# A change to a kernel

A Trainium2 kernel in raw Bass. Each change is traced through the code before it is run; then its result is given, and at the end why.

## The inputs

From the reference program:

~~~python
D_MODEL = 2048
BATCH = 1
SEQ = 256
DEPTH = 1
HEAD_DIM = 64
A_HEADS = 8
A_WIDTH = A_HEADS * HEAD_DIM
CHUNK = 128
B_WIDTH = 768
CONV_WIDTH = 3
DILATION_PATTERNS = ((128, 1), (512, 4), (2048, 16))
C_HEADS_PER_PATTERN = 4
C_HEADS = C_HEADS_PER_PATTERN * len(DILATION_PATTERNS)
C_WIDTH = C_HEADS * HEAD_DIM
D_MIX = A_WIDTH + B_WIDTH + C_WIDTH
PROJ_SIZES = (A_WIDTH, A_WIDTH, B_WIDTH, B_WIDTH, B_WIDTH, C_WIDTH, C_WIDTH, C_WIDTH)
PROJ_SPLITS = tuple(int(s) for s in np.cumsum(PROJ_SIZES)[:-1])
D_IN_PROJ = sum(PROJ_SIZES)
D_FF = 4 * D_MODEL
EPS = 1e-6
GRID_W = 64
MIX_W = D_MODEL
RWKV_W = MIX_W // 2
ATTN_W = MIX_W - RWKV_W
RWKV_HEADS = RWKV_W // HEAD_DIM
ATTN_Q_HEADS = ATTN_W // HEAD_DIM
ATTN_KV_HEADS = 4
KV_GROUPS = ATTN_Q_HEADS // ATTN_KV_HEADS
KV_W = ATTN_KV_HEADS * HEAD_DIM
DECAY_LORA = 96
AAA_LORA = 96
GATE_LORA = 256
GN_EPS = 64e-5
ROPE_THETA = 10000.0
ROPE_AXIS_DIM = HEAD_DIM // 2
Q_BLOCK = 128
NORM_EPS = 1e-6
PEER_HEADS = 8
def setup_inputs(seed=0):
    out = dict(first_inputs(seed))
    for name, value in second_inputs(seed + 1).items():
        if name != "x":
            out[name + "_2"] = value
    return out
def setup_inputs(seed=0):
    import zlib
    import numpy as np
    out = dict(_drawn_inputs(seed))
    spreads = {}
    factors = {'q_norm': 8.0,
     'k_norm': 8.0,
     'mlp_norm': 3.332,
     'w2_2': 6.513,
     'a0_2': 7.324,
     'lnx_w_2': 64.0,
     'lnx_b_2': 64.0,
     'q_norm_w_2': 23.938,
     'k_norm_w_2': 26.242,
     'norm1_w_2': 6.675,
     'norm2_w_2': 64.0,
     'normf_w_2': 7.742,
     'k_k_2': 3.886}
    for name, (base, spread) in spreads.items():
        noise = np.random.default_rng([zlib.crc32(name.encode()), seed]).standard_normal(out[name].shape)
        drawn = base * np.exp(spread * noise) if base else spread * noise
        out[name] = __import__('jax').numpy.asarray(drawn.astype(out[name].dtype))
    for name, factor in factors.items():
        out[name] = (out[name] * factor).astype(out[name].dtype)
    return out
~~~

## The kernel

This version passes the check below. Parts that the changes do not touch are left out, as marked.

~~~python
from contextlib import ExitStack
import numpy as np
import concourse.bass as bass
from concourse import mybir
from concourse.alu_op_type import AluOpType as ALU
F32 = mybir.dt.float32
BF16 = mybir.dt.bfloat16
U32 = mybir.dt.uint32
ACT = mybir.ActivationFunctionType
AX = mybir.AxisListType.X
P = 128
T = 256
D = 2048
KD = D // P
HD = 64
EPS = 1e-6
GN_EPS = 64e-5
HALF = 8
BLK = HALF * P
RAW = 28
RING = 4
DECAY = float(np.exp(-0.5))
NEG = -1e30
LOWEST = -3.0e38
STAGES = [("w_in", 44, 2), ("w_out", 16, 2), ("mlp_in", 64, 2), ("mlp_out", 16, 8),
# ... lines 26 to 33 left out
UNITS = {n: u for n, u, _ in STAGES}
PER = {n: p for n, _, p in STAGES}
FP32_BLOCKS = 88
PARAMS = [("attn_norm", 16), ("mlp_norm", 16), ("norm1", 16), ("norm2", 16), ("normf", 16),
# ... lines 38 to 44 left out
NPAR = _c
def build(nc, A):
    V, S_, PE, G_ = nc.vector, nc.scalar, nc.tensor, nc.gpsimd
    with ExitStack() as ctx:
        def sb(name, words):
            return ctx.enter_context(nc.sbuf_tensor(name, [P, words], F32))
        def sem(name):
            return ctx.enter_context(nc.semaphore(name))
# ... lines 53 to 61 left out
        ps = ctx.enter_context(nc.psum_tensor("ps", [P, 8, 512], F32))
# ... lines 63 to 67 left out
        ident, ones, blockones, iota = (cst[:, i * P:(i + 1) * P] for i in range(4))
        def words(base, n, inner=None, buf=arena):
            v = buf[:, base:base + n]
            return v if inner is None else v.rearrange("p (c t) -> p c t", t=inner)
        def col(name, i=0):
            return par[:, PCOL[name] + i:PCOL[name] + i + 1]
        pT = words(0, 44 * T, T)
        yT = words(11264, 4096, T)
        PR = words(15360, 24 * T, T)
# ... lines 77 to 96 left out
        def by_pattern(v):
            return v.rearrange("p (q g j) -> p q g j", q=2, g=3)
        hid = arena[:, 0:16384].bitcast(BF16).rearrange("p (v c t) -> p v c t", v=2, c=64)
        pT2 = words(0, 42 * T, T)
        R0, K0, V0, WL, AL, GL, Q0, KK0, VV0 = 0, 8, 16, 24, 26, 28, 30, 38, 40
        AQ = words(10752, 4096).rearrange("p (c k v t) -> p c k v t", c=8, k=4, v=2)
        BG = words(14848, 4096).rearrange("p (c k v t) -> p c k v t", c=8, k=4, v=2)
        lw, LL, EE, aa = (words(18944 + 2048 * i, 2048, T) for i in range(4))
        lora = words(27136, 2048)
        WW = words(18944, 2048).rearrange("p (c o t) -> p c o t", c=8, o=2)
        TR = words(20992, 2048).rearrange("p (s c t) -> p s c t", s=2, c=8)
        MT = words(23040, 1024, P)
        Mc = words(24064, 512, HD)
        Yc = words(24576, 512, HD)
        YY = words(25088, 1024, P)
        RS = words(24576, 512, HD)
        idc = words(32672, 64)
        BGt = words(26112, 1024, P)
        UV = words(27136, 1024, P)
        BD = words(28160, 1024, P)
        YS = words(29184, 2048, T)
        PC = words(31232, 32, 4)
# ... lines 119 to 125 left out
        PCM = words(2048, 1024, P, buf=hbuf)
        SP_ = words(3072, 1024, P, buf=hbuf)
# ... lines 128 to 156 left out
        ET = words(0, 768, T, buf=aux)
        OH = words(768, 2048, buf=aux).rearrange("p (s v t n) -> p s v t n", s=4, v=2, t=2)
# ... lines 159 to 184 left out
        Y_WAITS = [(2, 2, 4, 8), (9, 9, 12, 16)]
# ... lines 186 to 191 left out
        bt_ready, bt_copied, vt_ready, vt_copied = sem("bg_transposed"), sem("bg_copied"), sem("v_transposed"), sem("v_copied")
        t_done, nt0, n0_ready, n0_done = sem("level_masked"), sem("inverseT_begun"), sem("inverse_begun"), sem("inverse_begun_copied")
        x_ready, yt_done, yb_done = sem("level_product"), sem("level_factor"), sem("level_factor_diagonal")
        m_mm, mt_mm, mc_done, mt_done, idc_ready = sem("inverse_ready"), sem("inverseT_ready"), sem("inverse_copied"), sem("inverseT_copied"), sem("identities")
        sp_done, r_ready, rs_done, u_ready, u_done = sem("state_decayed"), sem("rhs_ready"), sem("rhs_copied"), sem("u_ready"), sem("u_copied")
        dl_ready, ym_ready, bd_done, yg_done = sem("state_sums"), sem("out_sums"), sem("state_done"), sem("out_copied")
# ... lines 198 to 206 left out
        tp_ready, tp_done, tr0 = sem("triangles_ready"), sem("triangles_masked"), sem("levels_zeroed")
        bd0, pcm_done = sem("state_zeroed"), sem("chunk_decay_spread")
        SITES = ["qk", "kk", "mean", "var", "bonus", "gate", "gqa", "rope"]
        BANKS = {"qk": 6, "kk": 4, "mean": 4, "var": 4, "bonus": 4, "gate": 4, "gqa": 5, "rope": 5}
        SUMS = ["qk", "kk", "mean", "var", "bonus", "gqa"]
        ROOTS = ["qk", "kk", "var", "gqa"]
        def banks_before(site):
            return sum(BANKS[x] for x in SITES[:SITES.index(site)])
        def time_chunk(g):
            return g if g < 4 else 7 - g
        block = ctx.enter_context(nc.Block())
        def stage_done(name):
            return UNIT0[name] + UNITS[name]
        def for_units(e, name, make_part, take_out, first=0, stop=None):
            n, per = UNITS[name], PER[name]
            end = stop or n
            def pair(i, last):
                for r in range(2):
                    for j in range(per):
                        if not (last and per * r + RING + j >= 2 * per):
                            make_part(i, per * r + RING + j, (per * r + j) % RING)
                    take_out(2 * i + r, r)
            with e.Fori(first // 2, end // 2 - 1) as i:
                pair(i, False)
            pair(end // 2 - 1, end == n)
        def lo_part(e, E, name):
            b0, per = BLOCK0[name], PER[name]
            def make(i, k, slot):
                e.wait_ge(hi_done, 2 * per * i + (b0 + k + 1))
                E.tensor_tensor(sv[:, slot, 1], wv[:, slot], sv[:, slot, 0], ALU.subtract).then_inc(lo_done, 1)
            return make
# ... lines 238 to 242 left out
            def load(src, s, slot):
                sp.dma_start(wring[:, slot * BLK:(slot + 1) * BLK], src[s]).then_inc(w_arrived[slot], 16)
# ... lines 245 to 264 left out
        def _(act):
            def hi_part(name):
                b0, per = BLOCK0[name], PER[name]
                def make(i, k, slot):
                    act.wait_ge(w_arrived[slot], (16 * 2 * per // RING) * i + 16 * (FP32_BLOCKS + b0 + k - slot) // RING + 16)
                    if b0 + k >= RING or not isinstance(i, int):
                        act.wait_ge(blk_mm, 2 * per * i + (b0 + k - RING + 1))
                    S_.activation(sv[:, slot, 0], wv[:, slot], ACT.Copy).then_inc(hi_done, 1)
                return make
            def ahead(name):
                for k in range(RING):
                    hi_part(name)(0, k, k)
            def norm(n):
                if n == 0:
                    act.wait_ge(x_in, 16)
                    for j in range(4):
                        S_.activation(scr[:, 4 * j:4 * j + 4], x3[:, 4 * j:4 * j + 4], ACT.Square).then_inc(sq_ready, 1)
                act.wait_ge(m_ready, n + 1)
                S_.activation(n_s, n_m, ACT.Abs_reciprocal_sqrt).then_inc(rt_ready, 1)
                if n in (1, 2, 3):
                    for j in range(4):
                        act.wait_ge(hf_ready, 4 * n + j + 1)
                        S_.activation(h_hi[:, 4 * j:4 * j + 4], scr[:, 4 * j:4 * j + 4], ACT.Copy).then_inc(hhi_ready, 1)
            def split_hi(n, groups):
                for j in range(4):
                    act.wait_ge(y_ready, Y_WAITS[n][j])
                    S_.activation(h_hi[:, 4 * j:4 * j + 4], groups[j], ACT.Copy).then_inc(yhi_ready, 1)
            act.dma_start(words(21504, 1536), A["dmask"]).then_inc(mask_in, 16)
            act.dma_start(words(23040, 1024), A["sgu_w"]).then_inc(sguw_in, 16)
# ... lines 294 to 297 left out
            with act.Fori(0, UNITS["w_in"] // 2) as i:
                for r in range(2):
                    act.wait_ge(f_mm, 4 * i + (2 * r + 2))
                    S_.activation(pT[:, 2 * i + r], ps[:, r, 0:T], ACT.Copy).then_inc(freed, 1)
            ahead("w_out")
            act.wait_ge(freed, 44)
            S_.activation(qk_sq, pT[:, 26:38], ACT.Square).then_inc(sq_heads, 1)
            for tt in range(2):
                act.wait_ge(tr_ready, tt + 1)
                S_.activation(vtok_a[:, tt], ps[:, 2 + tt, :], ACT.Copy).then_inc(tr_freed, 1)
            for tt in range(2):
                act.wait_ge(tr_ready, 3 + tt)
                S_.activation(vtok_c[:, tt, 0:512], ps[:, 4 + 2 * tt, :], ACT.Copy).then_inc(tr_freed, 1)
                S_.activation(vtok_c[:, tt, 512:768], ps[:, 5 + 2 * tt, 0:256], ACT.Copy).then_inc(tr_freed, 1)
            act.wait_ge(hm_ready, 1)
            S_.activation(hsr, hsm, ACT.Abs_reciprocal_sqrt).then_inc(hrt_ready, 1)
# ... lines 314 to 323 left out
            for hd in range(12):
                act.wait_ge(pt_ready, hd + 1)
                if hd >= 2:
                    act.wait_ge(pv_ready, hd - 1)
                S_.activation(PTs[:, hd % 2], ps[:, 2 + hd % 2, 0:384], ACT.Copy).then_inc(pt_copied, 1)
            split_hi(0, [yT[:, 4 * j:4 * j + 4] for j in range(4)])
            for_units(act, "w_out", hi_part("w_out"), lambda u, r: None)
            ahead("mlp_in")
            norm(1)
            def relu(u, r):
                act.wait_ge(blk_mm, 2 * u + (BLOCK0["mlp_in"] + 2))
                act.wait_ge(freed, u + (UNIT0["mlp_in"] - 1))
                S_.activation(rl[:, r], ps[:, r, 0:T], ACT.Relu).then_inc(relu_done, 1)
# ... lines 337 to 345 left out
            def scale_z(u, r):
                act.wait_ge(blk_mm, 2 * u + (BLOCK0["w_in2"] + 2))
                S_.activation(pT2[:, u], ps[:, r, 0:T], ACT.Copy, scale=c0[:, bass.ds(u, 1)]).then_inc(z_scaled, 1)
            S_.preload_act_table(ACT.Copy)
            for_units(act, "w_in2", hi_part("w_in2"), scale_z)
# ... lines 351 to 354 left out
            def root(site, n):
                act.wait_ge(hm_ready, ROOTS.index(site) + 1)
                S_.activation(hr2[:, 0:n], hm2[:, 0:n], ACT.Abs_reciprocal_sqrt).then_inc(hrt_ready, 1)
# ... lines 358 to 360 left out
            for d in range(2):
                if d == 1:
                    act.wait_ge(bd_done, 4)
                    act.wait_ge(yg_done, 4)
                    act.dma_start(lora, A["lora"][1]).then_inc(lora_in, 16)
                for c in range(8):
                    act.wait_ge(zl_ready, 8 * d + c // 2 + 1)
                    S_.activation(lw[:, c], ps[:, c // 2, (c % 2) * T:(c % 2 + 1) * T], ACT.Sigmoid, bias=col("w0", 8 * d + c)).then_inc(zl_used, 1)
                for c in range(8):
                    act.wait_ge(zl_ready, 8 * d + 4 + c // 2 + 1)
                    S_.activation(aa[:, c], ps[:, 4 + c // 2, (c % 2) * T:(c % 2 + 1) * T], ACT.Sigmoid, bias=col("a0", 8 * d + c)).then_inc(zl_used, 1)
                act.wait_ge(L_ready, d + 1)
                S_.activation(EE, lw, ACT.Exp, scale=-DECAY).then_inc(e_ready, 1)
                act.wait_ge(e_ready, 3 * d + 1)
                S_.activation(lw, LL, ACT.Exp, scale=DECAY).then_inc(e_ready, 1)
                act.wait_ge(e_used, d + 1)
                S_.activation(EE, LL, ACT.Exp, scale=-DECAY)
                S_.activation(PC, PC, ACT.Exp, scale=-DECAY).then_inc(e_ready, 1)
                for g in range(4 * d, 4 * d + 4):
                    for j in range(2):
                        act.wait_ge(vt_ready, 2 * g + j + 1)
                        S_.activation(UV[64:128, 4 * j:4 * j + 4], ps[64:128, 6 + j, :].rearrange("p (c t) -> p c t", t=P), ACT.Copy).then_inc(vt_copied, 1)
                    for n, j in ((0, 1), (1, 0)):
                        act.wait_ge(bt_ready, 2 * g + n + 1)
                        S_.activation(BGt[:, 4 * j:4 * j + 4], ps[:, 4 + j, :].rearrange("p (c t) -> p c t", t=P), ACT.Copy).then_inc(bt_copied, 1)
                    for j in range(2):
                        act.wait_ge(n0_ready, 2 * g + j + 1)
                        S_.activation(Mc[:, 4 * j:4 * j + 4], ps[:, j, 0:T].rearrange("p (c t) -> p c t", t=HD), ACT.Copy).then_inc(n0_done, 1)
                    for l in range(5):
                        if l < 4:
                            for j in range(2):
                                act.wait_ge(m_mm, 8 * g + 2 * l + j + 1)
                                S_.activation(Mc[:, 4 * j:4 * j + 4], ps[:, 2 + j, 0:T].rearrange("p (c t) -> p c t", t=HD), ACT.Copy).then_inc(mc_done, 1)
                        for j in range(2):
                            act.wait_ge(mt_mm, 10 * g + 2 * l + j + 1)
                            S_.activation(MT[:, 4 * j:4 * j + 4], ps[:, 4 + j, :].rearrange("p (c t) -> p c t", t=P), ACT.Copy).then_inc(mt_done, 1)
                    for j in range(2):
                        act.wait_ge(r_ready, 2 * g + j + 1)
                        S_.activation(RS[:, 4 * j:4 * j + 4], ps[:, 6 + j, 0:T].rearrange("p (c t) -> p c t", t=HD), ACT.Copy, scale=-1.0).then_inc(rs_done, 1)
            act.wait_ge(yg_done, 8)
            act.wait_ge(bd_done, 8)
            act.dma_start(lora, A["gate_w"]).then_inc(lora_in, 16)
            act.dma_start(words(31264, 640), A["cst_rope"]).then_inc(rope_in, 16)
# ... lines 404 to 409 left out
            act.wait_ge(v2_ready, 1)
            S_.activation(vtok2, ps[:, 7, :].rearrange("p (u n) -> p u n", u=2), ACT.Copy).then_inc(v2_copied, 1)
            def probabilities(pc):
                for m in range(4 * pc, 4 * pc + 4):
                    q, odd = m // 2, m % 2
                    act.wait_ge(g_max, m + 1)
                    S_.activation(PR2[:, m], ps[:, 4 + odd + 2 * (q % 2), 0:T], ACT.Exp, bias=g_negm[:, m:m + 1], accum_out=g_den[:, m:m + 1]).then_inc(g_exp, 1)
            probabilities(0)
            for pc in range(8):
                if pc < 7:
                    probabilities(pc + 1)
                for odd in range(2):
                    act.wait_ge(g_pt, 2 * pc + odd + 1)
                    S_.activation(PT2[:, odd], ps[:, odd, :], ACT.Copy).then_inc(g_ptc, 1)
            split_hi(1, [YS[:, 0:4], YS[:, 4:8], yA[:, 0:4], yA[:, 4:8]])
            act.wait_ge(y_split, 8)
# ... lines 426 to 429 left out
            def copy_q(u, r):
                act.wait_ge(blk_mm, 2 * u + (BLOCK0["w_pq"] + 2))
                S_.activation(qT2[:, u], ps[:, r, 0:T], ACT.Copy).then_inc(freed, 1)
            S_.preload_act_table(ACT.Copy)
            for_units(act, "w_pq", hi_part("w_pq"), copy_q)
            ahead("u_tab")
            for j in range(8):
                act.wait_ge(ks_ready, j + 1)
                S_.activation(s1[:, j // 4, 4 * (j % 4):4 * (j % 4) + 4], ps[:, (2 + j) % 8, :].rearrange("p (h n) -> p h n", n=P), ACT.Copy).then_inc(ks_copied, 1)
            def gelu_raw(u, r):
                act.wait_ge(blk_mm, 2 * u + (BLOCK0["u_tab"] + 2))
                S_.activation(G3[:, u + (P - RAW)], ps[:, r, 0:T], ACT.Gelu).then_inc(freed, 1)
# ... lines 442 to 445 left out
            act.wait_ge(slotsT, 1)
            S_.activation(ET[:, 0:2], ps[:, 2, :].rearrange("p (v t) -> p v t", v=2), ACT.Copy).then_inc(et_done, 1)
            S_.activation(ET[:, 2], ps[:, 3, 0:T], ACT.Copy).then_inc(et_done, 1)
            S_.preload_act_table(ACT.Copy)
            with act.Fori(0, T // 16) as i:
                for r in range(8):
                    act.wait_ge(g_mm, 8 * i + (r + 1))
                    S_.activation(G3[:, 0:P - RAW, bass.ds(16 * i + 2 * r, 2)], ps[:, 2 + r % 4, 0:T].rearrange("p (t e) -> p e t", t=2)[:, 0:P - RAW], ACT.Copy).then_inc(g_out, 1)
            def gelu(u, r):
                act.wait_ge(blk_mm, 2 * u + (BLOCK0["u_tab"] + 2))
                act.wait_ge(hidhi_done, u + (63 - RAW))
                S_.activation(gl[:, r], ps[:, r, 0:T], ACT.Gelu).then_inc(freed, 1)
# ... lines 458 to 467 left out
        def _(pool):
            pool.wait_ge(sguw_in, 16)
            G_.affine_select(out=sguw, in_=sguw, compare_op=ALU.is_ge, fill=0.0, base=0,
                             pattern=[[0, 8], [1, P]], channel_multiplier=-1).then_inc(sguw_ready, 1)
            def squares(n, name):
                u0, b = UNIT0[name], KD * (n - 1)
                pool.wait_ge(hf_ready, 4 * n)
                G_.memset(n_acc, 0.0).then_inc(acc0, 1)
                pool.wait_ge(acc0, n)
                with pool.Fori(0, KD // 2) as i:
                    for r in range(2):
                        pool.wait_ge(freed, 2 * i + (u0 + r + 1))
                        G_.tensor_tensor(n_sq[:, r], x3[:, 2 * i + r], x3[:, 2 * i + r], ALU.mult).then_inc(sq_chunk, 1)
                        pool.wait_ge(sq_chunk, 2 * i + (b + r + 1))
                        if n > 1 or r:
                            pool.wait_ge(acc_done, 2 * i + (b + r))
                        G_.tensor_tensor(n_acc, n_acc, n_sq[:, r], ALU.add).then_inc(acc_done, 1)
            squares(1, "w_out")
            squares(2, "mlp_out")
            for g in range(8):
                d, k = g // 4, time_chunk(g)
                if g:
                    pool.wait_ge(t_done, 12 * g)
                if g % 4 == 0:
                    Q_, GG = (b[:, :, :, 1].rearrange("p c k t -> p (c k) t") for b in (AQ, BG))
                    pool.wait_ge(e_ready, 3 * d + 3)
                    G_.tensor_tensor(Q_, pT2[:, R0:R0 + 8].rearrange("p c (k t) -> p (c k) t", t=64), EE.rearrange("p c (k t) -> p (c k) t", t=64), ALU.mult)
                    pool.wait_ge(kd_ready, d + 1)
                    kd = ksum if d == 0 else LL
                    G_.tensor_tensor(GG, kd.rearrange("p c (k t) -> p (c k) t", t=64), lw.rearrange("p c (k t) -> p (c k) t", t=64), ALU.mult).then_inc(prep2_done, 1)
                    if d == 1:
                        G_.tensor_tensor(ksum, ksum, LL, ALU.add).then_inc(prep2_done, 1)
                    pool.wait_ge(prep2_done, 2 * d + 1)
                    pool.wait_ge(prep_done, d + 1)
                    pool.wait_ge(mask2_in, 16)
                    G_.memset(YY, 0.0)
                    G_.memset(TR, 0.0).then_inc(tr0, 1)
                    G_.memset(BD, 0.0).then_inc(bd0, 1)
                    pool.wait_ge(bd0, d + 1)
                else:
                    pool.wait_ge(bd_done, g)
                G_.tensor_tensor(PCM, PC[:, :, k].unsqueeze(2).to_broadcast([P, 8, P]), blockones.unsqueeze(1).to_broadcast([P, 8, P]), ALU.mult).then_inc(pcm_done, 1)
                pool.wait_ge(pcm_done, g + 1)
                G_.tensor_tensor(SP_, BD, PCM, ALU.mult).then_inc(sp_done, 1)
                for l in range(6):
                    if l == 0:
                        pool.wait_ge(tp_done, g + 1)
                        pool.wait_ge(tr0, d + 1)
                    if l == 2:
                        pool.wait_ge(nt0, g + 1)
                    if l > 2:
                        pool.wait_ge(x_ready, 10 * g + 2 * (l - 2))
                    for odd in range(2):
                        b = HD * odd
                        if l or odd:
                            pool.wait_ge(t_done, 12 * g + 2 * l + odd)
                        else:
                            pool.wait_ge(sp_done, g + 1)
                        G_.tensor_tensor(TR[b:b + HD, l % 2, :, b:b + HD], Tp[b:b + HD], lev[b:b + HD, l].unsqueeze(1).to_broadcast([HD, 8, HD]), ALU.mult).then_inc(t_done, 1)
            pool.wait_ge(t_done, 96)
            squares(3, "w_out2")
            for k in range(RING):
                lo_part(pool, G_, "u_tab")(0, k, k)
            for_units(pool, "u_tab", lo_part(pool, G_, "u_tab"), lambda u, r: None, 0, RAW)
            with pool.Fori(0, T // 16) as i:
                for r in range(8):
                    pool.wait_ge(oh_ready, 8 * i + (r + 1))
                    G_.tensor_tensor(OH[:, r % 4, 1], OH[:, r % 4, 1], ET[:, 2, bass.ds(16 * i + 2 * r, 2)].unsqueeze(2).to_broadcast([P, 2, P]), ALU.mult).then_inc(ohg_ready, 1)
            pool.wait_ge(hid_done, 64 + P - RAW)
            squares(4, "v_tab")
        @block.vector
        def _(v):
            chain = [0]
            def link(ins):
                chain[0] += 1
                ins.then_inc(dve, 1)
                v.wait_ge(dve, chain[0])
            def ahead(name):
                for k in range(RING):
                    lo_part(v, V, name)(0, k, k)
            def rsqrt(y, m, y0, t, last):
                link(V.scalar_tensor_tensor(t, y0, -0.5, y0, ALU.mult, ALU.mult))
                link(V.tensor_tensor(t, t, m, ALU.mult))
                ins = V.scalar_tensor_tensor(y, t, 1.5, y0, ALU.add, ALU.mult)
                link(ins) if last is None else ins.then_inc(last, 1)
            def norm(n, gain):
                v.wait_ge(ms_ready, n + 1)
# ... lines 555 to 566 left out
            def split_lo(n, groups):
                for j in range(4):
                    v.wait_ge(yhi_ready, 4 * n + j + 1)
                    V.tensor_tensor(h_lo[:, 4 * j:4 * j + 4], groups[j], h_hi[:, 4 * j:4 * j + 4], ALU.subtract).then_inc(y_split, 1)
            def add_to_x(name):
                def take(u, r):
                    v.wait_ge(blk_mm, PER[name] * u + (BLOCK0[name] + PER[name]))
                    V.tensor_tensor(x3[:, u], x3[:, u], ps[:, r, 0:T], ALU.add).then_inc(freed, 1)
                return take
# ... lines 576 to 624 left out
            link(V.tensor_tensor(a_M, a_M, lse[:, :, 2], ALU.max))
            V.tensor_tensor(by_pattern(a_e), lse, a_M.unsqueeze(2).to_broadcast([P, 2, 3, 4]), ALU.subtract).then_inc(lse_ready, 1)
            link(V.reciprocal(a_den, a_den))
            v.wait_ge(alpha_ready, 1)
# ... lines 629 to 648 left out
            def square(u, r):
                v.wait_ge(relu_done, u + 1)
                V.scalar_tensor_tensor(sqr[:, r], ps[:, r, 0:T], 0.0, rl[:, r], ALU.max, ALU.mult).then_inc(freed, 1)
                v.wait_ge(freed, u + (UNIT0["mlp_in"] + 1))
                V.tensor_copy(hid[:, 0, u], sqr[:, r]).then_inc(hidhi_done, 1)
                v.wait_ge(hidhi_done, u + 1)
                V.tensor_tensor(hid[:, 1, u], sqr[:, r], hid[:, 0, u], ALU.subtract).then_inc(hid_done, 1)
# ... lines 656 to 661 left out
            def shift_z(u, r):
                v.wait_ge(z_scaled, u + 1)
                V.scalar_tensor_tensor(pT2[:, u, 1:T], ps[:, r, 0:T - 1], par[:, bass.ds(u + PCOL["mu_prev"], 1)],
                                       pT2[:, u, 1:T], ALU.mult, ALU.add).then_inc(z_prev, 1)
                v.wait_ge(z_prev, u + 1)
                V.scalar_tensor_tensor(pT2[:, u, 0:T - 1], ps[:, r, 1:T], par[:, bass.ds(u + PCOL["mu_next"], 1)],
                                       pT2[:, u, 0:T - 1], ALU.mult, ALU.add).then_inc(freed, 1)
# ... lines 669 to 672 left out
            def from_banks(site, n, fn):
                b = banks_before(site)
                for j in range(n):
                    v.wait_ge(bc_ready, b + j + 1)
                    fn(j, ps[:, 2 + j, :].rearrange("p (c t) -> p c t", t=T)).then_inc(bc_used, 1)
                v.wait_ge(bc_used, b + n)
            def head_sums(site, n, scale, add):
                v.wait_ge(hs_ready, SUMS.index(site) + 1)
                dst = hm2 if site in ROOTS else hy2
                sem_, op = (hm_ready, ALU.max if site == "kk" else ALU.add) if site in ROOTS else (hr_ready, ALU.add)
                ins = V.tensor_scalar(dst[:, 0:512], ps[0:8, 0, :], scale, add, ALU.mult, op)
                if n > 512:
                    ins = V.tensor_scalar(dst[:, 512:n], ps[0:8, 1, 0:n - 512], scale, add, ALU.mult, op)
                ins.then_inc(sem_, 1)
                if site in ROOTS:
                    v.wait_ge(hrt_ready, ROOTS.index(site) + 1)
                    rsqrt(hy2[:, 0:n], hm2[:, 0:n], hr2[:, 0:n], ht2[:, 0:n], None if site == "kk" else hr_ready)
# ... lines 690 to 695 left out
            def by64(t):
                return t.rearrange("p c (k t) -> p (c k) t", t=64)
            v.wait_ge(mask2_in, 16)
            V.tensor_tensor(idc, ident[:, 0:HD], ident[:, HD:P], ALU.add).then_inc(idc_ready, 1)
            v.wait_ge(idc_ready, 1)
            for d in range(2):
# ... lines 702 to 711 left out
                A_, B_ = (b[:, :, :, 0].rearrange("p c k t -> p (c k) t") for b in (AQ, BG))
# ... lines 713 to 724 left out
                for g in range(4 * d, 4 * d + 4):
                    k = time_chunk(g)
                    mask = wmask[:, d].unsqueeze(1).to_broadcast([P, 4, P])
                    v.wait_ge(tp_ready, g + 1)
                    V.tensor_tensor(Tp, ps[:, 7, :].rearrange("p (c t) -> p c t", t=HD), wmask[:, d, 0:HD].unsqueeze(1).to_broadcast([P, 8, HD]), ALU.mult).then_inc(tp_done, 1)
                    for q in range(4):
                        half, odd = q // 2, q % 2
                        v.wait_ge(ws_ready, 4 * g + q + 1)
                        V.tensor_tensor(WW[:, 4 * half:4 * half + 4, odd], ps[:, 2 * odd + half, :].rearrange("p (c t) -> p c t", t=P), mask, ALU.mult).then_inc(w_done, 1)
                    v.wait_ge(t_done, 12 * g + 2)
                    V.tensor_tensor(MT, ident.unsqueeze(1).to_broadcast([P, 8, P]), TR[:, 0], ALU.subtract).then_inc(nt0, 1)
                    for l in range(5):
                        for j in range(2):
                            v.wait_ge(x_ready, 10 * g + 2 * l + j + 1)
                            x = ps[:, j, 0:T].rearrange("p (c t) -> p c t", t=HD)
                            if l < 4:
                                V.tensor_tensor(Yc[:, 4 * j:4 * j + 4], idc.unsqueeze(1).to_broadcast([P, 4, HD]), x, ALU.subtract).then_inc(yt_done, 1)
                        for j in range(2):
                            for b in (0, HD):
# ... lines 744 to 746 left out
                    for j in range(2):
                        v.wait_ge(u_ready, 2 * g + j + 1)
                        V.tensor_copy(UV[0:64, 4 * j:4 * j + 4], ps[0:64, j, :].rearrange("p (c t) -> p c t", t=P)).then_inc(u_done, 1)
                    v.wait_ge(sp_done, g + 1)
                    for j in range(2):
                        v.wait_ge(dl_ready, 2 * g + j + 1)
# ... lines 753 to 757 left out
                    if d == 0:
                        V.tensor_copy(ys, out).then_inc(yg_done, 1)
                    else:
                        V.tensor_tensor(ys, ys, out, ALU.add).then_inc(yg_done, 1)
# ... lines 762 to 788 left out
            def maxima(pc):
                for m in range(4 * pc, 4 * pc + 4):
                    q, odd = m // 2, m % 2
                    v.wait_ge(g_sc, m + 1)
                    V.reduce_max(g_negm[:, m:m + 1], ps[:, 4 + odd + 2 * (q % 2), 0:T], AX, negate=True).then_inc(g_max, 1)
# ... lines 794 to 849 left out
            gate = e12g[:, 2].rearrange("p u (h n) -> p u h n", h=8)
            V.tensor_tensor(gate, best, best[:, :, :, 0:1].to_broadcast([P, 2, 8, 16]), ALU.subtract).then_inc(gd_ready, 1)
            bflat = bi.rearrange("p u h n -> p (u h n)")
            V.tensor_single_scalar(ab[:, 0:256], bflat, 4, ALU.logical_shift_right)
# ... lines 854 to 863 left out
            link(V.reciprocal(gsum, gsum))
            V.tensor_tensor(gate, gate, gsum.unsqueeze(3).to_broadcast([P, 2, 8, 16]), ALU.mult).then_inc(slots_ready, 1)
            v.wait_ge(et_done, 2)
            def gate_raw(i, r):
                v.wait_ge(g_out, 8 * i + (r + 1))
                raw = G3[:, P - RAW:P, bass.ds(16 * i + 2 * r, 2)]
                V.tensor_tensor(raw, raw, ps[:, 2 + r % 4, 0:T].rearrange("p (t e) -> p e t", t=2)[:, P - RAW:P], ALU.mult).then_inc(raw_gated, 1)
            def onehots(i, waits):
                for r in range(8):
                    if waits or r >= 4:
                        v.wait_ge(g_mm, 8 * i + (r - 3))
                    V.tensor_tensor(OH[:, r % 4], iota.unsqueeze(1).unsqueeze(1).to_broadcast([P, 2, 2, P]),
                                    ET[:, 0:2, bass.ds(16 * i + 2 * r, 2)].unsqueeze(3).to_broadcast([P, 2, 2, P]), ALU.is_equal).then_inc(oh_ready, 1)
                    if r >= 3:
                        gate_raw(i, r - 3)
                    elif waits:
                        gate_raw(i - 1, r + 5)
# ... lines 881 to 887 left out
            def gated(u, r):
                v.wait_ge(freed, u + (UNIT0["u_tab"] + 1))
                V.tensor_tensor(gm[:, r], gl[:, r], G3[:, u - RAW], ALU.mult).then_inc(gm_done, 1)
                v.wait_ge(gm_done, u + (1 - RAW))
                V.tensor_copy(Gb[:, u - RAW, 0], gm[:, r]).then_inc(hidhi_done, 1)
                v.wait_ge(hidhi_done, u + (65 - RAW))
                V.tensor_tensor(Gb[:, u - RAW, 1], gm[:, r], Gb[:, u - RAW, 0], ALU.subtract).then_inc(hid_done, 1)
            def gated_and_split(u, r):
                gated(u, r)
                V.tensor_copy(gr[:, r], G3[:, u + (P - 2 * RAW)]).then_inc(raw_out, 1)
                v.wait_ge(raw_out, u + (1 - RAW))
                V.tensor_copy(Gb[:, u + (P - 2 * RAW), 0], gr[:, r]).then_inc(raw_hi, 1)
                v.wait_ge(raw_hi, u + (1 - RAW))
                V.tensor_tensor(Gb[:, u + (P - 2 * RAW), 1], gr[:, r], Gb[:, u + (P - 2 * RAW), 0], ALU.subtract).then_inc(raw_done, 1)
# ... lines 902 to 908 left out
        def _(pe):
            mm, tr = PE.matmul, PE.transpose
            def norm(n):
                if n:
                    pe.wait_ge(acc_done, KD * n)
                    ins = mm(ps[:, 7, 0:T], ones, n_acc, start=True, stop=True)
                else:
                    for c in range(KD):
                        if c % 4 == 0:
                            pe.wait_ge(sq_ready, c // 4 + 1)
                        ins = mm(ps[:, 7, 0:T], ones, scr[:, c], start=c == 0, stop=c == KD - 1)
                ins.then_inc(ms_ready, 1)
# ... lines 921 to 941 left out
            def from_h(name, first=0, stop=None, parts_ready=None):
                product(name, lambda kt: h_hi[:, kt], lambda kt: h_lo[:, kt], first, stop, parts_ready)
# ... lines 944 to 946 left out
            def w_in_pair(i, waits):
                for r in range(2):
                    if waits:
                        pe.wait_ge(freed, 2 * i + (r - 1))
                    for j in range(2):
                        pe.wait_ge(w_arrived[2 * r + j], 16 * i + 16)
                        for k in range(HALF):
                            kt = HALF * j + k
                            ins = mm(ps[:, r, 0:T], wv[:, 2 * r + j, k], scr[:, kt], start=kt == 0, stop=kt == KD - 1)
                        ins.then_inc(f_mm, 1)
# ... lines 957 to 975 left out
            for n in range(2):
                pe.wait_ge(tr_freed, n + 1 if n == 0 else 2)
                if n == 0:
                    pe.wait_ge(tr_freed, 2)
# ... lines 980 to 999 left out
            def pt(hd):
                pe.wait_ge(psc_ready, hd + 1)
                if hd >= 2:
                    pe.wait_ge(pt_copied, hd - 1)
                tr(ps[:, 2 + hd % 2, 0:P], PR[:, 2 * hd, 0:P], ident)
                tr(ps[:, 2 + hd % 2, P:2 * P], PR[:, 2 * hd + 1, 0:P], ident)
                tr(ps[:, 2 + hd % 2, 2 * P:3 * P], PR[:, 2 * hd + 1, P:2 * P], ident).then_inc(pt_ready, 1)
            pt(0)
            for hd in range(12):
# ... lines 1009 to 1024 left out
            def head_sums(site, src, n):
                pe.wait_ge(hr_ready, SUMS.index(site))
                for c in range(n):
                    g = c // 4
                    ins = mm(ps[0:8, g // 2, (g % 2) * T:(g % 2 + 1) * T], sel8[:, c % 4], src[:, c], start=c % 4 == 0, stop=c % 4 == 3 or c == n - 1)
                ins.then_inc(hs_ready, 1)
            def to_channels(site, n, fn):
                pe.wait_ge(bc_used, banks_before(site))
                for c in range(n):
                    ins = fn(ps[:, 2 + c // 2, (c % 2) * T:(c % 2 + 1) * T], c)
                    if c % 2:
                        ins.then_inc(bc_ready, 1)
            def heads_back(site, n):
                pe.wait_ge(hr_ready, SUMS.index(site) + 1)
                to_channels(site, n, lambda out, c: mm(out, selT8[:, c % 4], hy2[:, (c // 4) * T:(c // 4 + 1) * T], start=True, stop=True))
# ... lines 1040 to 1042 left out
            for d in range(2):
                pe.wait_ge(lora_in, 16 * d + 16)
                pe.wait_ge(lin_ready, 2)
                pe.wait_ge(bc_used, banks_before("mean"))
                if d == 1:
                    pe.wait_ge(bd_done, 4)
                    pe.wait_ge(yg_done, 4)
                for w in range(2):
                    for c in range(8):
                        ins = mm(ps[:, 4 * w + c // 2, (c % 2) * T:(c % 2 + 1) * T], lora[:, w * 1024 + c * P:w * 1024 + (c + 1) * P],
                                 pT2[:, (AL if w else WL) + d], start=True, stop=True)
                        if c % 2:
                            ins.then_inc(zl_ready, 1)
                pe.wait_ge(prep_done, d + 1)
                pe.wait_ge(prep2_done, 2 * d + 1)
                for g in range(4 * d, 4 * d + 4):
                    k = time_chunk(g)
                    for c in range(8):
                        ins = tr(ps[:, 6 + c // 4, (c % 4) * P:(c % 4 + 1) * P], words((V0 + c) * T + 64 * k - 64, P), ident)
                        if c % 4 == 3:
                            ins.then_inc(vt_ready, 1)
                    for c in (4, 5, 6, 7, 0, 1, 2, 3):
                        if c == 0 and g % 4:
                            pe.wait_ge(yg_done, g)
                        ins = tr(ps[:, 4 + c // 4, (c % 4) * P:(c % 4 + 1) * P], BG[:, c, k].rearrange("p v t -> p (v t)"), ident)
                        if c % 4 == 3:
                            ins.then_inc(bt_ready, 1)
                    pe.wait_ge(vt_copied, 2 * g + 2)
                    for c in range(8):
                        for b in (0, HD):
                            ins = mm(ps[b:b + HD, 7, c * HD:(c + 1) * HD], BG[b:b + HD, c, k, 0], AQ[b:b + HD, c, k, 0], start=True, stop=True)
                    ins.then_inc(tp_ready, 1)
                    if g % 4:
                        pe.wait_ge(bd_done, g)
                    for q in range(4):
                        half, odd = q // 2, q % 2
                        b = HD * odd
                        for c in range(4 * half, 4 * half + 4):
                            ins = mm(ps[:, 2 * odd + half, (c % 4) * P:(c % 4 + 1) * P], BG[b:b + HD, c, k].rearrange("p v t -> p (v t)"),
                                     AQ[b:b + HD, c, k].rearrange("p v t -> p (v t)"), start=True, stop=True)
                        ins.then_inc(ws_ready, 1)
                    pe.wait_ge(nt0, g + 1)
                    pe.wait_ge(w_done, 4 * g + 4)
                    for c in range(8):
                        ins = mm(ps[:, c // 4, (c % 4) * HD:(c % 4 + 1) * HD], MT[:, c], idc, start=True, stop=True)
                        if c % 4 == 3:
                            ins.then_inc(n0_ready, 1)
                    for l in range(5):
                        pe.wait_ge(t_done, 12 * g + 2 * l + 4)
                        for c in range(8):
                            if c % 4 == 0:
# ... lines 1094 to 1102 left out
                                pe.wait_ge(mt_done, 10 * g + 2 * (l - 1) + c // 4 + 1)
                            if l < 4:
                                if c % 4 == 0:
                                    pe.wait_ge(yt_done, 8 * g + 2 * l + c // 4 + 1)
                                ins = mm(ps[:, 2 + c // 4, (c % 4) * HD:(c % 4 + 1) * HD], MT[:, c], Yc[:, c], start=True, stop=True)
                                if c % 4 == 3:
                                    ins.then_inc(m_mm, 1)
                        for c in range(8):
                            if c % 4 == 0:
                                pe.wait_ge(yb_done, 10 * g + 2 * l + c // 4 + 1)
                                if l == 0:
                                    pe.wait_ge(bt_copied, 2 * g + 2)
                            ins = mm(ps[:, 4 + c // 4, (c % 4) * P:(c % 4 + 1) * P], YY[:, c], MT[:, c], start=True, stop=True)
                            if c % 4 == 3:
                                ins.then_inc(mt_mm, 1)
                    pe.wait_ge(tp_done, g + 1)
                    if g % 4 == 0:
                        pe.wait_ge(bd0, d + 1)
                    for c in range(8):
                        for odd in range(2):
                            b = HD * odd
                            o = ps[b:b + HD, 6 + c // 4, (c % 4) * HD:(c % 4 + 1) * HD]
                            mm(o, AQ[:, c, k, 0], BD[:, c, b:b + HD], start=True, stop=False)
                            ins = mm(o, WW[64:128, c, odd, 0:64], UV[64:128, c, b:b + HD], start=False, stop=True)
                        if c % 4 == 3:
                            ins.then_inc(r_ready, 1)
                    for c in range(8):
                        if c % 4 == 0:
                            pe.wait_ge(rs_done, 2 * g + c // 4 + 1)
                            pe.wait_ge(mt_done, 10 * g + 8 + c // 4 + 1)
                        for odd in range(2):
# ... lines 1134 to 1146 left out
                    ins.then_inc(ym_ready, 1)
            pe.wait_ge(yg_done, 8)
            head_sums("mean", YS, 8)
            heads_back("mean", 8)
# ... lines 1151 to 1157 left out
            def gate_sums(out, c):
                mm(out, lora[:, c * P:(c + 1) * P], pT2[:, GL], start=True, stop=False)
                return mm(out, lora[:, 1024 + c * P:1024 + (c + 1) * P], pT2[:, GL + 1], start=False, stop=True)
# ... lines 1161 to 1172 left out
            def scores(pc):
                for m in range(4 * pc, 4 * pc + 4):
                    q, odd = m // 2, m % 2
                    b, qt = HD * odd, q % 2
                    if m >= 4:
                        pe.wait_ge(g_exp, m - 3)
                    mm(ps[:, 4 + odd + 2 * (q % 2), 0:T], pT2[b:b + HD, Q0 + pc, qt * P:(qt + 1) * P], pT2[b:b + HD, KK0 + pc // 4], start=True, stop=True).then_inc(g_sc, 1)
# ... lines 1180 to 1216 left out
            def gates(i, waits):
                for r in range(8):
                    pe.wait_ge(ohg_ready, 8 * i + (r + 1))
                    if waits or r >= 4:
                        pe.wait_ge(raw_gated, 8 * i + (r - 3))
                    for t in range(2):
                        ins = mm(ps[:, 2 + r % 4, t * P:(t + 1) * P], OH[:, r % 4, 0, t], OH[:, r % 4, 1, t], start=True, stop=True)
                    ins.then_inc(g_mm, 1)
# ... lines 1225 to 1233 left out
def blocks(w):
    k, n = w.shape
    return np.ascontiguousarray(w.reshape(k // (HALF * P), HALF, P, n // P, P).transpose(3, 0, 2, 1, 4)).reshape(-1, P, BLK)
def chunked(v):
    return np.ascontiguousarray(np.asarray(v).reshape(-1, P).T)
def constants():
# ... lines 1240 to 1255 left out
    for d, (a, q) in enumerate((((s < t), (s <= t)), ((s > t), (s >= t)))):
        rw[:, d * P:(d + 1) * P] = np.tile(np.concatenate([a, q], axis=1), (2, 1))
    for l in range(6):
        rw[:, 256 + 64 * l:320 + 64 * l] = np.tile((s >> (l + 1) == t >> (l + 1)) & (s >> l != t >> l), (2, 1))
# ... lines 1260 to 1272 left out
def layout(i):
# ... lines 1274 to 1282 left out
    src = {"attn_norm": g["attn_norm"][0], "mlp_norm": g["mlp_norm"][0], "norm1": g["norm1_w_2"][0], "norm2": g["norm2_w_2"][0],
           "normf": g["normf_w_2"], "conv_w": g["conv_w"][0].reshape(-1), "q_norm": np.tile(g["q_norm"][0], 2),
           "k_norm": np.tile(g["k_norm"][0], 2), "q_norm2": np.tile(g["q_norm_w_2"][0], 2), "k_norm2": np.tile(g["k_norm_w_2"][0], 2),
# ... lines 1286 to 1302 left out
Q_ORDER = [0, 4, 1, 5, 2, 6, 3, 7, 8, 12, 9, 13, 10, 14, 11, 15]
def spread(w):
    out = np.zeros((w.shape[0], 42 * P), w.dtype)
    out[:, 0:3072] = w[:, 0:3072]
    for j in range(4):
        out[:, 3072 + P * j:3072 + P * j + 96] = w[:, 3072 + 96 * j:3168 + 96 * j]
    out[:, 3584:3840] = w[:, 3456:3712]
    if w.shape[1] > 3712:
        q = w[:, 3712:4736].reshape(-1, 16, HD)[:, Q_ORDER].reshape(-1, 1024)
        out[:, 3840:4864] = q
        out[:, 4864:5376] = w[:, 4736:5248]
    return out
_INS = ["cst_main", "cst_sel", "dmask", "cst_rw", "cst_rope", "params", "x", "sgu_w", "sgu_b", "lora", "gate_w", "subkeys",
        "w_in", "w_out", "mlp_in", "mlp_out", "w_in2", "w_out2", "w_pq", "u_tab", "v_tab"]
def kernel(**inputs):
    import concourse.bacc as bacc
    from concourse.bass_utils import run_bass_kernel_spmd
    nc = bacc.Bacc("TRN2", target_bir_lowering=False, num_devices=1)
    arrays = layout(inputs)
    A = {n: nc.dram_tensor("in_" + n, arrays[n].shape, F32, kind="ExternalInput").ap() for n in _INS}
    A["out"] = nc.dram_tensor("out", (P, KD * T), F32, kind="ExternalOutput").ap()
    build(nc, A)
    r = run_bass_kernel_spmd(nc, [{"in_" + n: arrays[n] for n in _INS}], core_ids=[0])
    out = r.results[0]["out"]
    return np.ascontiguousarray(out.reshape(P, KD, T).transpose(2, 1, 0)).reshape(1, T, D)
~~~

## The check

Each version is built for the chip and then run in the instruction-level simulator with its race detector on. The run must end, and the outputs must be finite and agree with the reference within bounds. A version can fail by a data race, a semaphore race, a deadlock, NaN or inf, wrong values, a read of memory that it has not written, or a refusal by the build. The simulator fills memory that was never written with NaN and refuses most reads of bytes that still belong to an earlier tile.

## Change 1, to the kernel above

~~~diff
--- before.py
+++ after.py
@@ -377,12 +377,14 @@
                 S_.activation(EE, LL, ACT.Exp, scale=-DECAY)
                 S_.activation(PC, PC, ACT.Exp, scale=-DECAY).then_inc(e_ready, 1)
                 for g in range(4 * d, 4 * d + 4):
-                    for j in range(2):
-                        act.wait_ge(vt_ready, 2 * g + j + 1)
-                        S_.activation(UV[64:128, 4 * j:4 * j + 4], ps[64:128, 6 + j, :].rearrange("p (c t) -> p c t", t=P), ACT.Copy).then_inc(vt_copied, 1)
-                    for n, j in ((0, 1), (1, 0)):
-                        act.wait_ge(bt_ready, 2 * g + n + 1)
-                        S_.activation(BGt[:, 4 * j:4 * j + 4], ps[:, 4 + j, :].rearrange("p (c t) -> p c t", t=P), ACT.Copy).then_inc(bt_copied, 1)
+                    for n, what in enumerate(("v0", "bg1", "bg0", "v1")):
+                        j = int(what[-1])
+                        if what[0] == "v":
+                            act.wait_ge(vt_ready, 2 * g + j + 1)
+                            S_.activation(UV[64:128, 4 * j:4 * j + 4], ps[64:128, 6 + j, :].rearrange("p (c t) -> p c t", t=P), ACT.Copy).then_inc(vt_copied, 1)
+                        else:
+                            act.wait_ge(bt_ready, 2 * g + n)
+                            S_.activation(BGt[:, 4 * j:4 * j + 4], ps[:, 4 + j, :].rearrange("p (c t) -> p c t", t=P), ACT.Copy).then_inc(bt_copied, 1)
                     for j in range(2):
                         act.wait_ge(n0_ready, 2 * g + j + 1)
                         S_.activation(Mc[:, 4 * j:4 * j + 4], ps[:, j, 0:T].rearrange("p (c t) -> p c t", t=HD), ACT.Copy).then_inc(n0_done, 1)
@@ -502,18 +504,21 @@
                     pool.wait_ge(mask2_in, 16)
                     G_.memset(YY, 0.0)
                     G_.memset(TR, 0.0).then_inc(tr0, 1)
-                    G_.memset(BD, 0.0).then_inc(bd0, 1)
-                    pool.wait_ge(bd0, d + 1)
-                else:
-                    pool.wait_ge(bd_done, g)
-                G_.tensor_tensor(PCM, PC[:, :, k].unsqueeze(2).to_broadcast([P, 8, P]), blockones.unsqueeze(1).to_broadcast([P, 8, P]), ALU.mult).then_inc(pcm_done, 1)
-                pool.wait_ge(pcm_done, g + 1)
-                G_.tensor_tensor(SP_, BD, PCM, ALU.mult).then_inc(sp_done, 1)
                 for l in range(6):
                     if l == 0:
                         pool.wait_ge(tp_done, g + 1)
                         pool.wait_ge(tr0, d + 1)
                     if l == 2:
+                        pool.wait_ge(t_done, 12 * g + 4)
+                        if g % 4 == 0:
+                            G_.memset(BD, 0.0).then_inc(bd0, 1)
+                            pool.wait_ge(bd0, d + 1)
+                        else:
+                            pool.wait_ge(bd_done, g)
+                        G_.tensor_tensor(PCM, PC[:, :, k].unsqueeze(2).to_broadcast([P, 8, P]), blockones.unsqueeze(1).to_broadcast([P, 8, P]), ALU.mult).then_inc(pcm_done, 1)
+                        pool.wait_ge(pcm_done, g + 1)
+                        G_.tensor_tensor(SP_, BD, PCM, ALU.mult).then_inc(sp_done, 1)
+                        pool.wait_ge(sp_done, g + 1)
                         pool.wait_ge(nt0, g + 1)
                     if l > 2:
                         pool.wait_ge(x_ready, 10 * g + 2 * (l - 2))
@@ -521,8 +526,6 @@
                         b = HD * odd
                         if l or odd:
                             pool.wait_ge(t_done, 12 * g + 2 * l + odd)
-                        else:
-                            pool.wait_ge(sp_done, g + 1)
                         G_.tensor_tensor(TR[b:b + HD, l % 2, :, b:b + HD], Tp[b:b + HD], lev[b:b + HD, l].unsqueeze(1).to_broadcast([HD, 8, HD]), ALU.mult).then_inc(t_done, 1)
             pool.wait_ge(t_done, 96)
             squares(3, "w_out2")
@@ -1058,20 +1061,22 @@
                 for g in range(4 * d, 4 * d + 4):
                     k = time_chunk(g)
                     for c in range(8):
-                        ins = tr(ps[:, 6 + c // 4, (c % 4) * P:(c % 4 + 1) * P], words((V0 + c) * T + 64 * k - 64, P), ident)
-                        if c % 4 == 3:
-                            ins.then_inc(vt_ready, 1)
-                    for c in (4, 5, 6, 7, 0, 1, 2, 3):
-                        if c == 0 and g % 4:
-                            pe.wait_ge(yg_done, g)
-                        ins = tr(ps[:, 4 + c // 4, (c % 4) * P:(c % 4 + 1) * P], BG[:, c, k].rearrange("p v t -> p (v t)"), ident)
-                        if c % 4 == 3:
-                            ins.then_inc(bt_ready, 1)
-                    pe.wait_ge(vt_copied, 2 * g + 2)
-                    for c in range(8):
                         for b in (0, HD):
                             ins = mm(ps[b:b + HD, 7, c * HD:(c + 1) * HD], BG[b:b + HD, c, k, 0], AQ[b:b + HD, c, k, 0], start=True, stop=True)
                     ins.then_inc(tp_ready, 1)
+                    def v_to_tokens(j):
+                        for c in range(4):
+                            ins = tr(ps[:, 6 + j, c * P:(c + 1) * P], words((V0 + 4 * j + c) * T + 64 * k - 64, P), ident)
+                        ins.then_inc(vt_ready, 1)
+                    v_to_tokens(0)
+                    for j in (1, 0):
+                        if j == 0 and g % 4:
+                            pe.wait_ge(yg_done, g)
+                        for c in range(4):
+                            ins = tr(ps[:, 4 + j, c * P:(c + 1) * P], BG[:, 4 * j + c, k].rearrange("p v t -> p (v t)"), ident)
+                        ins.then_inc(bt_ready, 1)
+                    pe.wait_ge(tp_done, g + 1)
+                    v_to_tokens(1)
                     if g % 4:
                         pe.wait_ge(bd_done, g)
                     for q in range(4):
@@ -1115,7 +1120,7 @@
                             ins = mm(ps[:, 4 + c // 4, (c % 4) * P:(c % 4 + 1) * P], YY[:, c], MT[:, c], start=True, stop=True)
                             if c % 4 == 3:
                                 ins.then_inc(mt_mm, 1)
-                    pe.wait_ge(tp_done, g + 1)
+                    pe.wait_ge(vt_copied, 2 * g + 2)
                     if g % 4 == 0:
                         pe.wait_ge(bd0, d + 1)
                     for c in range(8):
~~~

### Trace

1. Hunks in order.
 - ACT, chunk loop: the order of copies becomes v0, bg1, bg0, v1. It touches `UV[64:128]`, `BGt`, banks 4 to 7, `vt_ready`, `vt_copied`, `bt_ready` and `bt_copied`.
 - Pool: the `BD` memset, `PCM`, `SP_` and their waits move from before the level loop to l == 2. They gain a wait `t_done >= 12g+4` and a wait `sp_done >= g+1`.
 - Pool: the `sp_done` wait at l = 0, odd = 0 goes.
 - PE: the triangle products into bank 7 come first, followed by v0 (bank 6), bg1 (bank 5), bg0 (bank 4), a wait on `tp_done`, and v1 (bank 7).
 - PE before the rhs sums: `tp_done` is replaced by `vt_copied >= 2g+2`.

2. ACT wait values. `enumerate` gives n = 0..3.
 - v0 waits `vt_ready >= 2g+1`. bg1 has n = 1 and waits `bt_ready >= 2g+1`. bg0 has n = 2 and waits `2g+2`. v1 has j = 1 and waits `vt_ready >= 2g+2`.
 - PE increments `vt_ready` after v0 and after v1, and `bt_ready` after bg1 and then bg0.
 - For g = 0 the waits are 1, 1, 2, 2; for g = 3 they are 7, 7, 8, 8; for g = 7 they are 15, 15, 16, 16. Each wait names exactly the group whose bank is copied, and the increments of each semaphore come from one engine.
 - `int(what[-1])` gives 0 or 1, so the slices are the old ones.

3. PE indices. v_to_tokens(j) reads `words((V0 + 4 * j + c) * T + 64 * k - 64, P)` into `ps[:, 6 + j, c*P...]`, which equals the old c // 4, c % 4 form. The BG transposes use `4 * j + c` into bank 4 + j, also the same. `ins` inside the function is its own local, and `k` is the current chunk when called.

4. Does the triangle product overwrite bank 7 while something still reads it?
 - In chunk g-1 bank 7 last held the rhs sums, copied by ACT into `RS`. PE waited `rs_done` up to 2(g-1)+2 before the u products, so that read is over.
 - At g = 4 the lora products also used bank 7, read by the `aa` sigmoids. PE waits `prep_done >= d+1` before the chunk loop. The vector lines behind `prep_done` are left out, but the old v transposes wrote banks 6 and 7 at this same point under the same waits.
 - Operands `BG[...,0]` and `AQ[...,0]` are the vector's `A_`, `B_`, behind `prep_done`.
 - The halves b = 0 and 64 write different quadrants, so two row tiles do not meet in one bank × quadrant.

5. Bank 7 is then read by the vector engine for `Tp`, with `.then_inc(tp_done, 1)`. v0 writes bank 6, and the BG transposes write banks 5 and 4. The next write to bank 7 is v1, behind `pe.wait_ge(tp_done, g + 1)`. The Trainium skill's PSUM page warns that any two engines on one bank and quadrant collide even at different addresses; here the read completes before v1. Then ACT reads bank 7, and the next PE writer is the rhs group in banks 6 and 7, behind `vt_copied >= 2g+2`, which covers v0 and v1. The old reason for waiting `tp_done` there is now met earlier in the PE stream.

6. Is `UV[64:128]` still safe?
 - ACT's v0 copy overwrites it after `vt_ready`, incremented by a transpose issued after all chunk g-1 products. The TensorE page states that matmuls complete in program order, so the older readers are finished.
 - Its new reader, the rhs product with `UV[64:128, c, ...]`, follows `vt_copied`. `BGt` has the same protection for its overwrite, and PE waits `bt_copied >= 2g+2` before writing banks 4 and 5 at level 0.

7. Bank 4 may still hold the out sums that the vector reads. `if j == 0 and g % 4: pe.wait_ge(yg_done, g)` still stands before bg0. At g = 4 PE has waited `yg_done` 4. Banks 0 to 3 keep their `bd_done` wait ahead of the ws products.

8. Is the earlier `Tp` write safe against Pool, which reads `Tp` at level 5 of chunk g-1? PE at l = 4 waited `t_done >= 12(g-1)+12 = 12g`, before `tp_ready` g+1; the vector waits `tp_ready`. Thus all twelve reads are done. MT's earlier overwrite at `nt0` likewise follows PE's last use of MT.

9. Pool levels 0 and 1 no longer stand behind `bd_done`.
 - They write TR slots 0 and 1, last read by PE at levels 3 and 4 of chunk g-1. The l = 0 wait `tp_done >= g+1` needs `tp_ready` g+1, which PE raises after those products. That closes both slots.
 - At g = 0 and 4, `tr0 >= d+1` orders the memset before the first level write, across the Q7 cores too.
 - With `sp_done` gone, l = 0, odd = 0 has no input from `SP_`; it needs only Tp and `lev`.

10. The moved state work, at l = 2.
 - At g = 0: t_done 4, memset BD, bd0 1, PCM, `pcm_done` 1, `SP_`, `sp_done` 1, then nt0 1. At g = 1: t_done 16, `bd_done` 1. At g = 4: t_done 52, bd0 2. At g = 7: t_done 88, `bd_done` 7, `sp_done` 8.
 - Could BD be read before its memset? PE's rhs waits `bd0 >= d+1` on g % 4 == 0. The vector's state update follows `sp_done >= g+1`.
 - `BD` lies inside the `lora` words 27136 to 29184. The memset now comes later than before, still behind `prep_done`; the DMA for d = 1 waits `bd_done` 4, and the gate weights wait `bd_done` 8.
 - `PC` is rewritten for d = 1 only after the vector has passed `sp_done` 4, so chunk 3's PCM read is over. `SP_` reuse waits `bd_done` g.
 - Operand shapes and engines are unchanged, all in SBUF.

11. Is there a cycle?
 - PE raises tp_ready first, and the vector answers with tp_done after finishing chunk g-1, including `bd_done` g and `yg_done` g. PE's bg0 wait needs only that earlier work.
 - Pool does levels 0 and 1 and reaches t_done 12g+4 without PE beyond tp_ready. Its `bd_done` g is already due. `nt0` needs t_done 12g+2 and the ws products, which need only tp_done and bd_done g.
 - PE's level 0 needs t_done 12g+4, present before Pool's state work. ACT's v1 copy precedes n0 in its queue; PE issues v1 before n0. No wait points back at itself.

12. Weighing: every removed wait has a substitute on the path. The riskiest new access is the triangle product in bank 7 ahead of the v transposes, closed by `rs_done` behind it and `pe.wait_ge(tp_done, g + 1)` before v1; next is TR level 0 without `bd_done`, closed by `pool.wait_ge(tp_done, g + 1)`. Constants and the left-out location of `Tp` cannot be checked, though no printed line points to an alias. The forecast is a pass.

Verdict before the run: it passes the check (chance of passing: 91 in 100).

### Result

The version passed the check.

## Why change 1 passed

A near version failed with a data race:

~~~text
RaceCondition: Serialization hazard (Pool instruction with Q7 core 0 writing SBUF partitions 64-79 then Pool instruction with Q7 core 4 writing SBUF partitions 64-79): the earlier instruction is Pool instruction #88 and engine Pool is only synchronized with Pool instructions through #87 when the current instruction issues; two Q7 cores both reading, or both writing, the same 16 SBUF partitions at the same time can corrupt data and hang the Pool engine (seen on trn2 hardware). Make the Pool engine wait for the earlier instruction's completion before it issues the current one.
Earlier instruction:
[cut]
~~~

From that version to this one:

~~~diff
--- before.py
+++ after.py
@@ -510,4 +510,5 @@
                         pool.wait_ge(tr0, d + 1)
                     if l == 2:
+                        pool.wait_ge(t_done, 12 * g + 4)
                         if g % 4 == 0:
                             G_.memset(BD, 0.0).then_inc(bd0, 1)
@@ -515,5 +516,4 @@
                         else:
                             pool.wait_ge(bd_done, g)
-                        pool.wait_ge(t_done, 12 * g + 4)
                         G_.tensor_tensor(PCM, PC[:, :, k].unsqueeze(2).to_broadcast([P, 8, P]), blockones.unsqueeze(1).to_broadcast([P, 8, P]), ALU.mult).then_inc(pcm_done, 1)
                         pool.wait_ge(pcm_done, g + 1)
~~~

The easiest place to break was the Pool queue at l == 2. The preceding TR multiply has odd = 1, so its operand starts at partition 64 and Q7 core 0 writes partitions 64-79. The moved `G_.memset(BD, 0.0)` starts at partition 0, so core 4 writes 64-79. Consecutive Pool instructions are no barrier between cores (GPSIMD page). The message adds the rule that two cores writing the same 16 partitions need a completion wait, even when the bytes differ.

Here `pool.wait_ge(t_done, 12 * g + 4)` stands before the branch. It counts both multiplies of levels 0 and 1, so value 4 at g = 0 means the odd = 1 multiply is complete. The near version had the same wait after the branch, so at g = 0 and 4 the memset could issue first. Instruction #88 is likely the level 1, odd = 1 multiply at g = 0; the message as cut does not name it.

The removed `sp_done` wait at l = 0 leaves no such pair. For g > 0, `pool.wait_ge(t_done, 12 * g)` completes the last odd multiply, and `tr0` covers the memset of `TR`. Later half changes keep `t_done, 12 * g + 2 * l + odd`.

On PE, bank 7 is kept by `pe.wait_ge(tp_done, g + 1)` before v1.

The trace in hindsight. The forecast was right, but the decisive hazard was not named. Step 10 gives the right sequence (at g = 0, `t_done` 4 comes before the BD memset) without saying why it matters. Step 9 tests the removed `sp_done` for inputs and does not ask about the change from start partition 64 to 0.

Step 11 is false in "which need only tp_done and bd_done g": PE reaches the ws products behind `pe.wait_ge(yg_done, g)` too, for g % 4 nonzero. The vector finishes that in chunk g-1, so no cycle follows.

Step 10 is also too wide in "`SP_` reuse waits `bd_done` g": that wait stands only in the `else` branch, so at g = 4 Pool does not make it. There the reuse stands behind `pool.wait_ge(tp_done, g + 1)`, which the vector engine raises only after its chunk 3 work.

Steps 4, 5 and 7 rest partly on left-out lines for what the out sums and level products write; step 12 leaves the place of `Tp` open. The pass settles those doubts for the simulator run only; a chip run is not run.

To carry over. When a Pool instruction is moved between others, compare the start partitions of its new neighbours: where they differ and the partitions overlap, check that a completion wait on the earlier one stands before the later one issues, even if they touch different buffers.
